# A change to a kernel

A Trainium2 kernel in raw Bass. Each change is traced through the code before it is run; then its result is given, and at the end why.

## The inputs

From the reference program:

~~~python
D_MODEL = 1024
BATCH = 1
SEQ = 256
DEPTH = 2
N_MIXERS = 2
N_META = 16
GRID_W = 64
NA_KH = 8
NA_KW = 16
NA_HEADS = 16
NA_HEAD_DIM = D_MODEL // NA_HEADS
DA_HEADS = 8
DA_HEAD_DIM = D_MODEL // (2 * DA_HEADS)
T5_BUCKETS = 32
T5_MAX_DIST = 128
Q_BLOCK = 128
D_FF = int(math.ceil(8 * D_MODEL / 3 / 128)) * 128
FFN_RES = 0.5
RMS_EPS = 1e-6
N_A_LAYERS = (DEPTH + 1) // 2
N_B_LAYERS = DEPTH // 2
DEPTH_2 = 1
MIX_WIDTH = D_MODEL
ATT_HEADS = 8
ATT_HEAD_DIM = 64
ATT_W = ATT_HEADS * ATT_HEAD_DIM
ROPE_DIM = ATT_HEAD_DIM // 4
ROPE_THETA = 500000.0
MOBA_BLOCK = 256
MOBA_TOPK = 3
Q_BLOCK_2 = 64
MLSTM_HEADS = 4
MLSTM_QK_DIM = 64
MLSTM_V_DIM = 128
ML_QK_W = MLSTM_HEADS * MLSTM_QK_DIM
ML_V_W = MLSTM_HEADS * MLSTM_V_DIM
MLSTM_CHUNK = 64
D_FF_2 = 4 * D_MODEL
EPS = 1e-6
IN_SPLITS = (ATT_W, ATT_W, ATT_W, ML_QK_W, ML_QK_W, ML_V_W, ML_V_W, MLSTM_HEADS, MLSTM_HEADS)
IN_WIDTH = 3 * ATT_W + 2 * ML_QK_W + 2 * ML_V_W + 2 * MLSTM_HEADS
_drawn_inputs = setup_inputs
def setup_inputs(seed=0):
    out = dict(first_inputs(seed))
    for name, value in second_inputs(seed + 1).items():
        if name != "x":
            out[name + "_2"] = value
    return out
def setup_inputs(seed=0):
    import zlib
    import numpy as np
    out = dict(_drawn_inputs(seed))
    spreads = {}
    factors = {'da_subln_g': 3.53,
     'g_mix_pre_2': 3.539,
     'b_igate_2': 64.0,
     'g_mlstm_out_2': 74.02,
     'g_mix_post_2': 16.738,
     'g_mlp_pre_2': 54.027,
     'g_mlp_post_2': 80.216}
    for name, (base, spread) in spreads.items():
        noise = np.random.default_rng([zlib.crc32(name.encode()), seed]).standard_normal(out[name].shape)
        drawn = base * np.exp(spread * noise) if base else spread * noise
        out[name] = __import__('jax').numpy.asarray(drawn.astype(out[name].dtype))
    for name, factor in factors.items():
        out[name] = (out[name] * factor).astype(out[name].dtype)
    return out
~~~

## The kernel

This version passes the check below. Parts that the changes do not touch are left out, as marked.

~~~python
import math
from contextlib import ExitStack
import numpy as np
import concourse.bass as bass
from concourse import mybir
ALU = mybir.AluOpType
ACT = mybir.ActivationFunctionType
AX_X = mybir.AxisListType.X
F32 = mybir.dt.float32
F32R = mybir.dt.float32r
I32 = mybir.dt.int32
P = 128
D = 1024
DC = D // P
NX = 256
NM = 16
NT = NX + NM
FF = 2816
FC = FF // P
FF2 = 4096
EPS = 1e-6
SCALE = 0.125
GRID_W, GRID_H, NA_KH, NA_KW = 64, 4, 8, 16
# ... lines 24 to 28 left out
PANEL_COLS = 256
CW = PANEL_COLS
SLOTS = 4
FFN_PARTS = ((0, 6), (6, 5), (11, 6), (17, 5))
MLP_PARTS = ((0, 8), (8, 8), (16, 8), (24, 8))
FULL = 8
G_NORM = 0
G_NA_BQKV = 96
G_NA_BO = 120
# ... lines 38 to 40 left out
G_MLP_POST = 152
G_MLSTM = 160
G_SUBLN = 164
G_COLS = 165
SUBS = [
    (0, 8, 0.5, NT, NT), (16, 24, 1.0, NT, NT), (32, 40, 0.5, NT, NT),
    (48, 56, 0.5, NT, NT), (64, 72, 1.0, NT, NX), (80, 88, 0.5, NX, NX),
    (G_MIX_PRE, G_MIX_POST, 1.0, NX, NX), (G_MLP_PRE, G_MLP_POST, 1.0, NX, NX),
]
NA, DA, MIX, MLP = 1, 4, 6, 7
# ... lines 51 to 62 left out
        self.p0, self.a0, self.panels, self.groups = panel, group, panels, groups
# ... lines 64 to 73 left out
    for panels, groups in shapes:
# ... lines 75 to 77 left out
PHASES = phases()
# ... lines 79 to 87 left out
    ph = PHASES[phase_index]
# ... lines 89 to 92 left out
def program(nc, A, out):
    with ExitStack() as ctx:
        def sem(name):
            return ctx.enter_context(nc.semaphore(name))
        start = (nc.sbuf_base + 63) // 64 * 64
        cursor = [start]
        def sb(name, shape, dt=F32, at=None):
            cur = cursor if at is None else at
            t = nc.alloc_sbuf_tensor_at(name, shape, dt, offset=cur[0])
            cur[0] += (4 * int(np.prod(shape[1:])) + 63) // 64 * 64
            return t
        w_lo = sb("w_lo", [P, SLOTS, FULL * CW], F32R, [cursor[0]])
        raw = sb("raw", [P, SLOTS, FULL * CW])
        w_hi = sb("w_hi", [P, SLOTS, FULL * CW], F32R)
# ... lines 107 to 111 left out
        y_at = cursor[0]
        y = sb("y", [P, DC, NT])
        z = sb("z", [P, 2, 2, 2, NT])
        z_at = cursor[0] - 8 * NT * 4
        sq_at = cursor[0]
# ... lines 117 to 119 left out
        sd = sb("sd", [P, NT])
        floor = sb("floor", [P, NT])
        gains = sb("gains", [P, G_COLS])
        ident = sb("ident", [P, P])
# ... lines 124 to 127 left out
        row_recip = sb("row_recip", [P, 32])
# ... lines 129 to 132 left out
        stat = sb("stat", [P, 4, 16])
        na_mask = sb("na_mask", [P, GRID_W])
        region = cursor[0]
        bias_at = region + 2 * FC * NT * 4
        end = bias_at + 32 * NT * 4
# ... lines 138 to 142 left out
        mlp_hi = sb("mlp_hi", [P, FF2 // P, NX], F32R, c)
        mlp_lo = sb("mlp_lo", [P, FF2 // P, NX], F32R, c)
# ... lines 145 to 150 left out
        cosined = sb("cosined", [P, DC, NX], F32, c)
        c = [x_hi_at]
        na_probs = sb("na_probs", [P, 16, NT], F32, c)
        c = [sq_at]
        gathered = sb("gathered", [P, 2, 2, P], F32, c)
        c = [x_lo_at]
        da_mix = sb("da_mix", [P, 2, NT], F32, c)
        da_turned = sb("da_turned", [P, 2, 3 * P], F32, c)
# ... lines 159 to 166 stand in the diff
        rpb_in = sb("rpb_in", [16, BAND_ROWS, BAND_W], F32, c)
        meta_in = sb("meta_in", [16, NM], F32, c)
        bands = sb("bands", [16, BANDS], F32, c)
        assert c[0] <= z_at
        c = [end]
        line = sb("line", [8, 2 * NT - 1 - NM], F32, c)
        assert c[0] <= nc.sbuf_usable_end
        c = [region]
        proj = sb("proj", [P, 24, NT], F32, c)
        v_rows = sb("v_rows", [P, 2, D], F32, c)
        v_meta = sb("v_meta", [NM, D], F32, c)
# ... lines 178 to 226 left out
        acc = ctx.enter_context(nc.psum_tensor("acc", [P, 2, 2, 512], F32))
        aux = ctx.enter_context(nc.psum_tensor("aux", [P, 4, 512], F32))
        acc_flat = acc[:, :, :, :].rearrange("p a b n -> p (a b) n")
# ... lines 230 to 236 left out
        w_lo_ready = sem("w_lo_ready")
        panel_used = sem("panel_used")
        acc_free = sem("acc_free")
        x_hi_ready = sem("x_hi_ready")
        x_ready = sem("x_ready")
        h_ready = sem("h_ready")
        half_done = sem("half_done")
        spread_ready = sem("spread_ready")
        h_scaled = sem("h_scaled")
# ... lines 246 to 248 left out
        sd_ready = sem("sd_ready")
# ... lines 250 to 254 left out
        hid_ready = sem("hid_ready")
# ... lines 256 to 271 left out
        lam_full = sem("lam_full")
        lam_step = sem("lam_step")
        lam_exp = sem("lam_exp")
        mix_full = sem("mix_full")
        gate_full = sem("gate_full")
# ... lines 277 to 287 stand in the diff
            mixers[k] = {n: sem(f"{tag}_{n}") for n in (
                "proj", "v_turned", "vm_turned", "v_copied", "v_copied_act", "vm_copied", "scores", "logits", "probs", "turned",
                "turned_copied", "turned_rest", "pv", "evicted", "stats", "weighted", "mixed", "o_step", "o_turned", "sd")}
        meta_scores = sem("meta_scores")
        meta_step = sem("meta_step")
# ... lines 293 to 325 left out
        def rows(w):
            return w.rearrange("(k p) n -> p k n", p=P)
        def source(phase_index, i, j):
            k, second = divmod(phase_index, 2)
            k0, nk = parts_of(phase_index)[j]
            if k in (NA, DA, MIX):
                first = {NA: A["na_w_qkv"][0], DA: A["da_w_qkv"][0], MIX: A["w_in_2"][0]}[k]
                last = {NA: A["na_w_o"][0], DA: A["da_w_o"][0], MIX: A["w_out_2"][0]}[k]
                if second:
                    return rows(last)[:, :, bass.ds(i * 4 * CW + j * CW, CW)]
# ... lines 336 to 342 stand in the diff
                return rows(A["ffn_w_down"][layer, half])[:, k0:k0 + nk, bass.ds(i * CW, CW)]
            w = A["ffn_w_up" if j % 2 else "ffn_w_gate"][layer, half]
            return rows(w)[:, :, bass.ds(i * 2 * CW + (j // 2) * CW, CW)]
        def attention_units(k):
            units = []
            if k == NA:
                for u in range(32):
                        t, hd = u // 2 % 2, u // 4 * 2 + u % 2
                        q = slice(64 * (hd % 2), 64 * (hd % 2) + 64)
                        o = acc_flat[:, 2 * t + hd // 8, 64 * (hd % 8):64 * (hd % 8) + 64]
# ... lines 353 to 365 left out
        def da_unit(u):
            t, hd, half = u // 16, u // 2 % 8, u % 2
# ... lines 368 to 377 left out
        V_SRC = {NA: list(range(16, 24)), DA: list(range(16, 24)), MIX: [8, 9, 10, 11, 16, 17, 18, 19]}
        def wait(eng, s, value):
            if isinstance(value, int) and value <= 0:
                return
            eng.wait_ge(s, value)
        block = ctx.enter_context(nc.Block())
        @block.sync
        def _(sp):
            def load(phase_index, i, j):
                ph = PHASES[phase_index]
                p = i * 4 + (ph.p0 + j)
# ... lines 389 to 395 stand in the diff
            sp.dma_start(gain_rows2[:, :], A["vectors"]).then_inc(in_full, 16)
            sp.dma_start(x_rows[:, :, :], A["x"][0].rearrange("(t p) d -> p t d", p=P)).then_inc(in_full, 16)
            sp.dma_start(meta_rows[:, :], A["meta_tokens"]).then_inc(in_full, 16)
            def tables_out():
                sp.wait_ge(bands_turned, 1)
                sp.dma_start(band_dram, bands[:, :]).then_inc(band_full, 16)
                sp.wait_ge(line_copied, 2)
                sp.dma_start(line_dram, line[:, :]).then_inc(line_full, 16)
# ... lines 404 to 410 left out
            def da_bias_in(hd):
                sp.dma_start(da_bias[:, hd, :, NM:NT],
                             bass.AP(line_dram.tensor, hd * reach, [[1, P], [P, 2], [1, NX]])).then_inc(da_bias_full, 16)
# ... lines 414 to 416 left out
            def value_blocks_in():
                sp.wait_ge(blocks_zeroed, 1)
                sp.wait_ge(mixers[NA]["vm_copied"], 1)
# ... lines 420 to 423 left out
            def between(n, panel):
# ... lines 425 to 427 left out
                if n == 5:
                    if panel == 0:
                        sp.wait_ge(line_full, 16)
                        sp.wait_ge(h_ready, DC * (NA + 2))
                    if panel < 8:
                        da_bias_in(panel)
                if n == 11 and panel == 0:
                    sp.wait_ge(h_ready, DC * (DA + 2))
                    for dst, src in ((causal[:, :], A["causal"]), (causal_t[:, :], A["causal_t"]),
                                     (rotate[:, :], A["rotate"]), (pick[:, :], A["pick"]), (freq[:, :], A["freq"]),
                                     (pos_i[:, :], A["positions_2"][0].partition_broadcast(P)),
                                     (tail[:, :, :], rows(A["w_in_2"][0])[:, :, 3072:3080])):
                        sp.dma_start(dst, src).then_inc(mix_full, 16)
# ... lines 441 to 446 stand in the diff
                    for i in range(2, 5):
                        for j in range(4):
                            load(n, i, j)
                            if i > 2:
                                diagonals_in(4 * i + j - 12)
                        if i == 2:
                            tables_out()
                            sp.wait_ge(band_full, 16)
                            for t in range(2):
                                sp.dma_start(na_bias[:, :, t, 0:NM],
                                             band_dram[:, BANDS - NM:BANDS].partition_broadcast(P)).then_inc(mask_full, 16)
                    first = 5
                if n in (1, 5, 11):
                    for panel in range(ph.panels):
                        load(n, panel // 4, panel % 4)
                        between(n, panel)
                elif bodies - first > 1:
                    with sp.Fori(first, bodies) as i:
                        for j in range(4):
                            load(n, i, j)
                elif bodies > first:
                    for j in range(4):
                        load(n, first, j)
                for j in range(ph.panels % 4):
# ... lines 471 to 482 stand in the diff
        @block.tensor
        def _(pe):
            def product(o, wh, wl, xh, xl, first, last):
                nc.tensor.matmul(o, wh, xh, start=first, stop=False)
                nc.tensor.matmul(o, wh, xl, start=False, stop=False)
                return nc.tensor.matmul(o, wl, xh, start=False, stop=last)
            def chunk(o, slot, q, xh, xl, k, first, last):
                for m in range(2):
                    w = slice(q * CW + m * P, q * CW + m * P + P)
                    mm = product(o[:, m, :], w_hi[:, slot, w], w_lo[:, slot, w], xh[:, k, :], xl[:, k, :], first, last)
                return mm
            def panel(n, i, j, free, o, chunks, first, last, rhs_hi, rhs_lo, wait_rhs, halfway=None, at=4, inside=None):
                p = i * 4 + (PHASES[n].p0 + j)
                pe.wait_ge(w_lo_ready, p + 1)
                if free is not None:
                    wait(pe, acc_free, free)
                for q, k in enumerate(chunks):
# ... lines 500 to 504 left out
                    mm = chunk(o[:, :, 0:rhs_hi.shape[2]], (PHASES[n].p0 + j) % SLOTS, q, rhs_hi, rhs_lo, k,
                               first and q == 0, last and q == len(chunks) - 1)
                mm.then_inc(panel_used, 1)
            def last_panel(k_, free, chunks, only, rhs_hi, rhs_lo):
# ... lines 509 to 514 left out
                for m in range(2):
                    for q, k in enumerate(chunks):
# ... lines 517 to 519 left out
                        mm = product(acc[:, 1, m, 0:tokens], w_hi[:, p % SLOTS, w], w_lo[:, p % SLOTS, w], rhs_hi[:, k, :],
# ... lines 521 to 523 left out
            def first_panels(k_, tokens):
                n = 2 * k_
                ph = PHASES[n]
                for k in range(DC):
# ... lines 528 to 538 left out
                    for j in range(2):
                        for m in range(2):
                            w = slice(k * CW + m * P, k * CW + m * P + P)
                            mm = nc.tensor.matmul(banks(n, 0, j)[:, m, 0:tokens], w_hi[:, (ph.p0 + j) % SLOTS, w],
# ... lines 543 to 579 left out
            def from_heads(k_, tokens):
# ... lines 581 to 586 left out
                last_panel(k_, ph.a0 + 2, range(8), True, x_hi[:, :, 0:tokens], x_lo[:, :, 0:tokens])
            def down(k_, units_before, rhs_hi, rhs_lo, parts, chunks_per_unit):
                n = 2 * k_ + 1
                ph = PHASES[n]
                def ready(k):
                    if k % chunks_per_unit == 0:
                        pe.wait_ge(hid_ready, units_before + k // chunks_per_unit + 1)
                for g in range(4):
                    for j, (k0, nk) in enumerate(parts):
                        if (g, j) == (3, 3):
                            last_panel(k_, None, range(k0, k0 + nk), False, rhs_hi, rhs_lo)
# ... lines 598 to 603 stand in the diff
                for half in range(2):
                    mm = nc.tensor.matmul(ps_sum[:, 0:tokens], ones[:, :], sq_sum[:, half, 0:tokens],
                                          start=half == 0, stop=half == 1)
                mm.then_inc(sum_ready, 1)
            def sum_most(k_, tokens):
                pe.wait_ge(sq_added, additions(2 * k_ + 1) + 3)
                pe.wait_ge(sd_ready, 2 * k_ + 1)
# ... lines 611 to 623 left out
            def turn_values(k, b):
# ... lines 625 to 631 left out
                for c in (2 * b, 2 * b + 1):
# ... lines 633 to 641 left out
                    for t in range(2):
                        tr = nc.tensor.transpose(aux[:, b, NX * (c % 2) + P * t:NX * (c % 2) + P * t + P],
                                                 proj[:, src, P * t:P * t + P], ident[:, :])
                tr.then_inc(s["v_turned"], 1)
                if b == 3 and k != MIX:
                    pe.wait_ge(s["v_copied"], 2)
                    for c, src in enumerate(V_SRC[k]):
                        tr = nc.tensor.transpose(aux[0:NM, c // 4, P * (c % 4):P * (c % 4) + P],
                                                 proj[:, src, NX:NT], ident[:, :])
                    tr.then_inc(s["vm_turned"], 1)
            def attention(k, between=None):
# ... lines 653 to 655 left out
                for step in range(n + 2):
# ... lines 657 to 666 left out
                    if step < n:
                        u = step
                        q, kk, w, bias, v0, vw, nb, rest, o = units[u]
# ... lines 670 to 874 left out
            for k in range(8):
# ... lines 876 to 878 left out
                if k == NA:
                    s = mixers[NA]
                    def meta_part(step):
                        if step == 2:
                            for hd in range(16):
                                q = slice(64 * (hd % 2), 64 * (hd % 2) + 64)
                                mm = nc.tensor.matmul(
# ... lines 886 to 888 left out
                        if step == 6:
                            pe.wait_ge(meta_step, 5)
                            for g in range(2):
                                tr = nc.tensor.transpose(acc_flat[:, 3, NM * g:NM * g + NM], meta_probs[:, 8 * g:8 * g + 8, :],
                                                         ident[0:NM, 0:NM])
                            tr.then_inc(meta_turn, 1)
                        if step == 8:
                            pe.wait_ge(meta_copied, 1)
                            pe.wait_ge(blocks_full, 16 * 16)
                            for g in range(2):
                                mm = nc.tensor.matmul(acc_flat[0:NM, 1 + 2 * g, :], meta_turned[:, g, :], v_blocks[:, g, :],
# ... lines 900 to 908 left out
                if k == MIX:
# ... lines 910 to 916 left out
                    for t in range(2):
                        nc.tensor.transpose(cols[:, 4 * t:4 * t + 4], gate[6][:, P * t:P * t + P], ident[0:4, 0:4])
                        tr = nc.tensor.transpose(cols[:, 8 + 4 * t:12 + 4 * t], gate[10][:, P * t:P * t + P], ident[0:4, 0:4])
                    tr.then_inc(cols_turned, 1)
                    pe.wait_ge(s["v_copied_act"], 2)
                    for step in range(5):
                        if step < 4:
                            hd = step
                            wait(pe, ml_w, hd - 1)
# ... lines 926 to 938 left out
                        if step >= 1:
                            hd = step - 1
                            pe.wait_ge(ml_w, hd + 1)
                            o = acc_flat[:, hd, :]
# ... lines 943 to 945 left out
                                             start=True, stop=False)
                            nc.tensor.matmul(o[:, NX:NX + P + 1], wt[:, hd % 2, NX:3 * P], v_ml[:, 1, hd, 0:P + 1],
                                             start=False, stop=True).then_inc(ml_pv, 1)
                    attention(k, rope_part)
                    turn_heads(k, False)
# ... lines 951 to 970 stand in the diff
                if isinstance(i, int):
                    n, local = next_panel(n, i * 4 + j)
                    i, j = divmod(local, 4)
                ph = PHASES[n]
                slot = (ph.p0 + j) % SLOTS
                size = parts_of(n)[j % 4][1] * CW // pieces
                w = slice(piece * size, piece * size + size)
                if piece == 0:
                    act.wait_ge(raw_full[slot], (i + ((ph.p0 + j) // 4 + 1)) * 16)
                ins = nc.scalar.activation(w_hi[:, slot, w], raw[:, slot, w], ACT.Copy)
                if piece == pieces - 1:
                    ins.then_inc(w_hi_ready, 1)
            def square(event, pair, src, tokens, bias=None):
                if pair == 0:
                    wait(act, sum_ready, event)
# ... lines 986 to 990 left out
                if bias is None:
                    nc.scalar.activation(dst, src, ACT.Square).then_inc(sq_ready, 1)
                else:
                    nc.scalar.activation(dst[:, 0, :], src[:, 0, :], ACT.Square, bias=bias[0])
                    nc.scalar.activation(dst[:, 1, :], src[:, 1, :], ACT.Square, bias=bias[1]).then_inc(sq_ready, 1)
            def square_half(k, m):
# ... lines 997 to 1003 left out
                bias = gains[:, G_NA_BO + 6 + m:G_NA_BO + 7 + m] if k == NA else 0.0
# ... lines 1005 to 1010 left out
            def deviation(k, tokens):
                act.wait_ge(sum_ready, 2 * k + 2)
                act.wait_ge(rstd_ready, 2 * k + 1)
                nc.scalar.activation(sd[:, 0:tokens], ps_post[:, 0:tokens], ACT.Sqrt, bias=eps[:, 0:1], scale=1.0 / D)\
                    .then_inc(sd_ready, 1)
                if k < MLP:
                    nc.scalar.activation(floor[:, 0:tokens], ps_post[:, 0:tokens], ACT.Identity, bias=eps[:, 1:2],
                                         scale=EPS / D).then_inc(floor_ready, 1)
            def deviation_in(k, tokens):
                if k == 0:
                    act.wait_ge(sum_ready, 1)
                    nc.scalar.activation(floor[:, 0:tokens], ps_sum[:, 0:tokens], ACT.Sqrt, bias=eps[:, 0:1], scale=1.0 / D)\
                        .then_inc(sd_ready, 1)
                else:
                    act.wait_ge(variance_ready, k)
                    nc.scalar.activation(floor[:, 0:tokens], floor[:, 0:tokens], ACT.Sqrt).then_inc(sd_ready, 1)
            def high_part(k, c):
                g0, _, _, tokens, _ = SUBS[k]
                act.wait_ge(h_ready, DC * k + c + 1)
                nc.scalar.activation(x_hi[:, c, 0:tokens], h[:, c, 0:tokens], ACT.Copy,
                                     scale=gains[:, g0 + c:g0 + c + 1]).then_inc(x_hi_ready, 1)
            def split_first(behind):
                tokens = SUBS[0][3]
                for c in range(DC):
                    high_part(0, c)
                behind()
                for pair in range(4):
                    square(0, pair, h[:, 2 * pair:2 * pair + 2, 0:tokens], tokens)
            def boundary(k):
                tokens = SUBS[k][4]
# ... lines 1041 to 1048 stand in the diff
                    if c % 2:
                        high(n, 0, 2, c // 2, 4)
                        square(n, c // 2, h[:, c - 1:c + 1, 0:tokens], tokens)
                high(n, 0, 3)
                deviation_in(k + 1, tokens)
                if k + 1 not in (NA, DA, MIX, MLP):
                    load_table(ACT.Silu)
            def bodies(n, step):
                ph = PHASES[n]
                total = ph.panels // 4
                loop_to = total if n % 2 == 0 and n // 2 not in (NA, DA, MIX) else 1
# ... lines 1060 to 1068 left out
                for j in range(ph.panels % 4):
                    step(total, j)
            def output_steps(n, k):
                tokens = SUBS[k][4]
                groups_of = PHASES[n].panels // PHASES[n].groups
                last = PHASES[n].panels - 1
                def step(i, j):
# ... lines 1076 to 1082 stand in the diff
                        square(2 * k + 1, g, acc[:, g % 2, :, 0:tokens], tokens, bias)
                    if local <= last - 2:
                        high(n, i, j + 2)
# ... lines 1086 to 1092 stand in the diff
                s = mixers[k]
                units = attention_units(k)
                n = len(units)
                for u in range(n + 1):
                    if between is not None:
                        between(u)
                    if u < n:
                        w = units[u][2]
                        act.wait_ge(s["logits"], u + 1)
                        wait(act, s["turned"], u - 1)
                        nc.scalar.activation(probs[:, u % 2, 0:w], logits[:, u % 2, 0:w], ACT.Exp, scale=-1.0,
                                             bias=neg_max[:, u:u + 1], accum_out=row_sums[:, u:u + 1])\
                            .then_inc(s["probs"], 1)
                    if u >= 1 and units[u - 1][7]:
                        v = u - 1
                        act.wait_ge(s["turned_copied"], v + 1)
                        wait(act, s["pv"], v - 1)
                        nc.scalar.activation(turned[0:NM, v % 2, 2 * P:3 * P], aux[0:NM, 2 + v % 2, 2 * P:3 * P],
                                             ACT.Copy).then_inc(s["turned_rest"], 1)
            def na_attention(between):
                s = mixers[NA]
                for u in range(4, 32):
                    between(u)
                    if u == 4:
                        act.wait_ge(panel_used, PHASES[2 * NA].p0 + 12)
                    na_exp(u)
            def na_exp(u):
# ... lines 1120 to 1123 left out
                    nc.scalar.activation(na_prob(u), logits[:, u % 2, :], ACT.Exp, scale=-1.0,
                                         bias=neg_max[:, u:u + 1], accum_out=row_sums[:, u:u + 1]).then_inc(s["probs"], 1)
            def da_exp(step):
                s = mixers[DA]
                for u in (2 * step, 2 * step + 1):
# ... lines 1129 to 1131 left out
                    nc.scalar.activation(da_probs[:, u % 4, :], logits[:, u % 2, :], ACT.Exp, scale=-1.0,
                                         bias=neg_max[:, u:u + 1], accum_out=row_sums[:, u:u + 1])\
                        .then_inc(s["probs"], 1)
            def da_attention():
                s = mixers[DA]
                def evict(idx):
# ... lines 1138 to 1140 left out
                    squares = sq[:, :, :, :].rearrange("p a b n -> p (a b n)")
# ... lines 1142 to 1213 left out
            for k in range(8):
# ... lines 1215 to 1217 left out
                if k in (NA, DA, MIX):
                    s = mixers[k]
                    def step(i, j):
# ... lines 1221 to 1234 left out
                        if k == NA:
                            a = i * 4 + (ph.a0 + j)
                            act.wait_ge(acc_free, a + 1)
                            for m in range(2):
                                col = (2 - i) * 8 + 2 * j + m
                                ins = nc.scalar.activation(
                                    proj[:, col, :], z[:, j % 2, 0, m, :], ACT.Identity,
                                    bias=gains[:, G_NA_BQKV + col:G_NA_BQKV + col + 1])
# ... lines 1243 to 1256 left out
                    if k == DA:
                        da_attention()
                        nc.scalar.activation(stat[:, 1, :], stat[:, 0, :], ACT.Sqrt, bias=eps[:, 0:1],
                                             scale=1.0 / P).then_inc(s["sd"], 1)
                        for c in range(8):
                            act.wait_ge(s["o_turned"], c + 1)
                            nc.scalar.activation(x_hi[:, c, 0:NX], aux[:, c % 4, 0:NX], ACT.Copy,
                                                 scale=gains[:, G_SUBLN:G_SUBLN + 1]).then_inc(x_hi_ready, 1)
                    if k == MIX:
                        for hd in range(4):
# ... lines 1267 to 1269 left out
                            nc.scalar.activation(ex[:, hd % 2, 0:NX], ex[:, hd % 2, 0:NX], ACT.Exp,
                                                 bias=r_col[:, 0, hd:hd + 1])
                            nc.scalar.activation(ex[:, hd % 2, NX:3 * P], ex[:, hd % 2, NX:3 * P], ACT.Exp,
                                                 bias=r_col[:, 1, hd:hd + 1]).then_inc(ml_exp, 1)
                        attention(k)
                        act.wait_ge(ml_norm, 5)
                        nc.scalar.activation(stat[:, 1, 0:8], stat[:, 0, 0:8], ACT.Sqrt, bias=eps[:, 0:1],
                                             scale=1.0 / P).then_inc(s["sd"], 1)
                        high(n, 2, 5)
                        for c in range(8):
# ... lines 1280 to 1285 left out
                            nc.scalar.activation(x_hi[:, c, 0:NX], src, ACT.Copy).then_inc(x_hi_ready, 1)
# ... lines 1287 to 1296 left out
                else:
                    before = ffns.index(k) * FC // 2
                    def step(i, j):
                        split(n, i, j)
                        a, u, unit = i * 4 + (ph.a0 + j), j // 2, i * 2 + (before + j // 2)
                        if j % 2 == 0:
                            act.wait_ge(acc_free, a + 1)
                            nc.scalar.activation(z[:, u, 0, :, 0:tokens], z[:, u, 0, :, 0:tokens], ACT.Silu)\
                                .then_inc(silu_ready, 1)
                        else:
                            act.wait_ge(hidf_ready, unit + 1)
                            nc.scalar.activation(hid_hi[:, bass.ds(i * 4 + (j // 2) * 2, 2), 0:tokens],
                                                 z[:, u, 1, :, 0:tokens], ACT.Copy).then_inc(hid_hi_ready, 1)
# ... lines 1310 to 1322 stand in the diff
                if isinstance(i, int):
                    n, local = next_panel(n, i * 4 + j)
                    i, j = divmod(local, 4)
                ph = PHASES[n]
                slot = (ph.p0 + j) % SLOTS
                w = slice(0, parts_of(n)[j % 4][1] * CW)
                dve.wait_ge(w_hi_ready, i * 4 + (ph.p0 + j + 1))
                nc.vector.tensor_tensor(w_lo[:, slot, w], raw[:, slot, w], w_hi[:, slot, w].bitcast(F32), ALU.subtract)\
                    .then_inc(w_lo_ready, 1)
            def reciprocal(k, tokens):
                dve.wait_ge(sd_ready, 2 * k + 1)
                nc.vector.reciprocal(rstd[:, 0, 0:tokens], floor[:, 0:tokens]).then_inc(rstd_ready, 1)
                dve.wait_ge(rstd_ready, max(2 * k, 1))
            def low_part(k, c):
                g0, _, _, tokens, _ = SUBS[k]
                dve.wait_ge(x_hi_ready, SPLIT_IN[k] + c + 1)
                nc.vector.scalar_tensor_tensor(
                    out=x_lo[:, c, 0:tokens], in0=h[:, c, 0:tokens], scalar=gains[:, g0 + c:g0 + c + 1],
                    in1=x_hi[:, c, 0:tokens].bitcast(F32), op0=ALU.mult, op1=ALU.subtract).then_inc(x_ready, 1)
            def add_squares(event, pair, tokens):
                dve.wait_ge(sq_ready, squares_before(event) + pair + 1)
                wait(dve, sq_added, additions(event) + pair - 1)
                nc.vector.tensor_tensor(sq_sum[:, :, 0:tokens], sq_sum[:, :, 0:tokens], sq[:, pair % 2, :, 0:tokens],
                                        ALU.add).then_inc(sq_added, 1)
# ... lines 1347 to 1352 left out
            def scale_h(k, c0, c1):
                tokens = SUBS[k][4]
                s = sd[:, 0:tokens].unsqueeze(1).broadcast_to([P, c1 - c0, tokens])
                nc.vector.tensor_tensor(h[:, c0:c1, 0:tokens], h[:, c0:c1, 0:tokens], s, ALU.mult).then_inc(scaled_ready, c1 - c0)
            def add_y(k, c0, c1):
                tokens = SUBS[k][4]
                dve.wait_ge(scaled_ready, DC * k + c1)
                nc.vector.tensor_tensor(h[:, c0:c1, 0:tokens], h[:, c0:c1, 0:tokens], y[:, c0:c1, 0:tokens], ALU.add)\
                    .then_inc(h_ready, c1 - c0)
            def residual(k):
                tokens = SUBS[k][4]
                for m in range(2):
                    dve.wait_ge(sq_ready, squares_before(2 * k + 1) + 4 + m)
                    ins = scaled_y(k, 6 + m, acc[:, 1, m, 0:tokens], tokens)
                ins.then_inc(acc_free, 1)
                dve.wait_ge(sd_ready, 2 * k + 2)
                scale_h(k, 0, 1)
                add_y(k, 0, 1)
                scale_h(k, 1, 2)
                add_y(k, 1, 2)
                if k < MLP:
                    low_part(k + 1, 0)
                for q in range(1, 4):
# ... lines 1376 to 1384 stand in the diff
                    if k < MLP:
                        low_part(k + 1, 2 * q - 1)
                if k == MLP:
                    return
                low_part(k + 1, 6)
                low_part(k + 1, 7)
                low(2 * k + 2, 0, 2)
                for pair in range(1, 4):
                    add_squares(2 * k + 2, pair, SUBS[k + 1][3])
                low(2 * k + 2, 0, 3)
            def variance(k, tokens):
                dve.wait_ge(sum_ready, 2 * k + 1)
                dve.wait_ge(floor_ready, k)
                nc.vector.scalar_tensor_tensor(out=floor[:, 0:tokens], in0=ps_sum[:, 0:tokens], scalar=1.0 / D,
                                               in1=floor[:, 0:tokens], op0=ALU.mult, op1=ALU.add).then_inc(variance_ready, 1)
            def unscale_h(k, part):
                tokens = SUBS[k][3]
                if part == 0:
                    nc.vector.reciprocal(rstd[:, 1, 0:tokens], sd[:, 0:tokens]).then_inc(rstd_ready, 1)
# ... lines 1404 to 1409 left out
                nc.vector.tensor_tensor(h[:, c, 0:tokens], h[:, c, 0:tokens], spread(1, tokens), ALU.mult)\
                    .then_inc(h_scaled, 1)
# ... lines 1412 to 1428 left out
            def evacuate(n, i, j, tokens, dst, p, factor=None):
                dve.wait_ge(panel_used, p + 1)
# ... lines 1431 to 1436 left out
                ins.then_inc(acc_free, 1)
            def bodies(n, step):
# ... lines 1439 to 1450 left out
                for j in range(ph.panels % 4):
                    step(total, j)
            def output_steps(n, k):
                ph = PHASES[n]
                tokens = SUBS[k][4]
                groups_of = ph.panels // ph.groups
# ... lines 1457 to 1463 stand in the diff
                            ins = scaled_y(k, 2 * g + m, acc[:, g % 2, m, 0:tokens], tokens)
                        ins.then_inc(acc_free, 1)
                    if local <= last - 2:
                        low(n, i, j + 2)
                    if local == last - 2 and k < MLP:
                        low(n, i, j + 3)
                        low(n, i, j + 4)
                    if k == 0 and local in (4, 6, 9, 11):
# ... lines 1472 to 1478 stand in the diff
                dve.wait_ge(bias_full[g], 16 * 16)
                dve.wait_ge(mask_full, 16 * 3)
                for hd in range(4 * g, 4 * g + 4):
                    b = na_bias[:, hd, :, NM:NT].rearrange("p t (y x) -> p t y x", y=4)
                    nc.vector.tensor_tensor(b, b, na_mask[:, :].unsqueeze(1).unsqueeze(1).broadcast_to([P, 2, 4, GRID_W]),
                                            ALU.add).then_inc(masked, 2)
# ... lines 1485 to 1490 left out
            def attention(k, between=None):
# ... lines 1492 to 1494 left out
                for u in range(n + 1):
                    if between is not None:
                        between(u)
                    if u < n:
                        q, kk, w, bias, v0, vw, nb, rest, o = units[u]
                        dve.wait_ge(s["scores"], u + 1)
                        wait(dve, s["probs"], u - 1)
# ... lines 1502 to 1519 left out
            def da_logits(u):
                s = mixers[DA]
                q, kk, bias = da_unit(u)
# ... lines 1523 to 1723 left out
            for k in range(8):
# ... lines 1725 to 1909 left out
                elif k == MLP:
                    def step(i, j):
# ... lines 1912 to 1917 left out
                        dve.wait_ge(acc_free, a + 1)
                        zz = z[:, j % 2, 0, :, 0:NX]
                        nc.vector.scalar_tensor_tensor(out=z[:, j % 2, 1, :, 0:NX], in0=zz, scalar=0.0, in1=zz,
                                                       op0=ALU.max, op1=ALU.mult).then_inc(hidf_ready, 1)
                        dve.wait_ge(hid_hi_ready, u + 1)
                        dst = bass.ds(i * 8 + 2 * j, 2)
                        nc.vector.tensor_tensor(mlp_lo[:, dst, :], z[:, j % 2, 1, :, 0:NX], mlp_hi[:, dst, :].bitcast(F32),
                                                ALU.subtract).then_inc(hid_ready, 1)
                    bodies(n, step)
                else:
                    before = ffns.index(k) * FC // 2
                    def step(i, j):
# ... lines 1930 to 1935 left out
                        if j % 2:
                            dve.wait_ge(silu_ready, unit + 1)
                            dve.wait_ge(acc_free, a + 1)
                            up = z[:, u, 1, :, 0:tokens]
                            nc.vector.tensor_tensor(up, up, z[:, u, 0, :, 0:tokens], ALU.mult).then_inc(hidf_ready, 1)
                            dve.wait_ge(hid_hi_ready, unit + 1)
                            dst = bass.ds(i * 4 + (j // 2) * 2, 2)
                            nc.vector.tensor_tensor(hid_lo[:, dst, 0:tokens], up, hid_hi[:, dst, 0:tokens].bitcast(F32),
                                                    ALU.subtract).then_inc(hid_ready, 1)
                    bodies(n, step)
# ... lines 1946 to 1955 stand in the diff
                for pair in range(1, 3):
                    pool.wait_ge(sq_ready, squares_before(event) + pair + 1)
                    wait(pool, sq_added, additions(event) + pair - 1)
                    nc.gpsimd.tensor_tensor(sq_sum[:, :, 0:tokens], sq_sum[:, :, 0:tokens],
                                            sq[:, pair % 2, :, 0:tokens], ALU.add).then_inc(sq_added, 1)
                pool.wait_ge(sq_added, additions(event) + 2)
                nc.gpsimd.tensor_tensor(sq_sum[:, 0, 0:tokens], sq_sum[:, 0, 0:tokens], sq_sum[:, 1, 0:tokens],
                                        ALU.add).then_inc(sq_added, 1)
            for k in range(8):
# ... lines 1965 to 1973 left out
                if k == MIX:
# ... lines 1975 to 1983 left out
                                            ALU.subtract).then_inc(tail_step, 1)
                    pool.wait_ge(rope_sin, 2)
                    pool.wait_ge(acc_free, PHASES[2 * k].a0 + 12)
                    for m in range(4):
# ... lines 1988 to 1994 stand in the diff
    nf = np.maximum(n, 1).astype(np.float32)
    large = 8 + (np.log(nf / np.float32(8)) / np.float32(math.log(16)) * np.float32(8)).astype(np.int32)
    large = np.minimum(large, 15)
    return np.where(rel > 0, 16, 0) + np.where(n < 8, n, large)
def shape_constants():
# ... lines 2000 to 2002 left out
    first = np.clip(col - NA_KW // 2, 0, GRID_W - NA_KW)
    inside = (col[None, :] >= first[:, None]) & (col[None, :] < first[:, None] + NA_KW)
# ... lines 2005 to 2028 left out
def kernel(**inputs):
# ... lines 2030 to 2035 left out
    A = {name: nc.dram_tensor(f"in_{name}", a.shape, mybir.dt.from_np(a.dtype), kind="ExternalInput").ap()
# ... lines 2037 to 2041 left out
~~~

## The check

Each version is built for the chip and then run in the instruction-level simulator with its race detector on. The run must end, and the outputs must be finite and agree with the reference within bounds. A version can fail by a data race, a semaphore race, a deadlock, NaN or inf, wrong values, a read of memory that it has not written, or a refusal by the build. The simulator fills memory that was never written with NaN and refuses most reads of bytes that still belong to an earlier tile. The race detector takes semaphore waits and drains, with what follows from them, as order. Queue order serves between TensorE's matmuls and transposes, except in the row-tile case below; on another engine it does not order a compute instruction's write after an earlier compute instruction's read, whatever the distance. It also counts as data races, when nothing orders them, two engines on one PSUM bank and 32-partition quadrant, reads included; two matmuls from different row tiles of one tiling mode into one bank and quadrant; and two Pool instructions in which different Q7 cores both read or both write the same 16 partitions, the cores being counted from each operand's start partition. A wait on an engine's compute instruction covers its earlier compute instructions. Most reads of SBUF or PSUM bytes last written under another tensor's name are refused, padding included.

## Change 1, to the kernel above

~~~diff
--- before.py
+++ after.py
@@ -159,8 +159,15 @@
         c = [z_at + 2 * NT * 4]
         da_probs = sb("da_probs", [P, 4, NT], F32, c)
         assert c[0] <= z_at + 8 * NT * 4
-        c = [region]
+        c = [region + 2 * (FF2 // P) * NX * 4]
         out_rows = sb("out_rows", [P, 2, D], F32, c)
+        scaled_rows = sb("scaled_rows", [P, 2, D], F32, c)
+        assert c[0] <= end
+        c = [y_at]
+        gain_wide = sb("gain_wide", [P, D], F32, c)
+        assert c[0] <= z_at
+        c = [sq_at]
+        squares = sb("squares", [P, 512], F32, c)
         c = [y_at]
         onehot = sb("onehot", [32, 2 * NT - 1 - NM], F32, c)
         table = sb("table", [32, 8], F32, c)
@@ -277,11 +284,15 @@
         table_loaded = sem("table_loaded")
         floor_ready = sem("floor_ready")
         variance_ready = sem("variance_ready")
-        sd_turned = sem("sd_turned")
-        rows_ready = sem("rows_ready")
         out_turned = sem("out_turned")
         out_copied = sem("out_copied")
-        out_copied_dve = sem("out_copied_dve")
+        gain_full = sem("gain_full")
+        quarter_done = sem("quarter_done")
+        quarter_square = sem("quarter_square")
+        quarter_scaled = sem("quarter_scaled")
+        row_bias = sem("row_bias")
+        row_sd = sem("row_sd")
+        row_rstd = sem("row_rstd")
         out_full = sem("out_full")
         mixers = {}
         for k, tag in ((NA, "na"), (DA, "da"), (MIX, "mix")):
@@ -336,7 +347,7 @@
                 return rows(first)[:, :, bass.ds(i * -1024 + (2048 + j * CW), CW)]
             if k == MLP:
                 if second:
-                    return rows(A["w_down_2"][0])[:, k0:k0 + nk, bass.ds(i * CW, CW)]
+                    return rows(A["w_down_2"][0])[:, bass.ds(i * 8 + 2 * j, 2), :]
                 return rows(A["w_up_2"][0])[:, :, bass.ds(i * 4 * CW + j * CW, CW)]
             layer, half = divmod([0, 2, 3, 5].index(k), 2)
             if second:
@@ -389,7 +400,8 @@
                 slot = (ph.p0 + j) % SLOTS
                 nk = parts_of(phase_index)[j][1]
                 wait(sp, panel_used, p - 3)
-                sp.dma_start(raw[:, slot, 0:nk * CW].rearrange("p (k n) -> p k n", n=CW),
+                width = D if phase_index == 2 * MLP + 1 else CW
+                sp.dma_start(raw[:, slot, 0:nk * CW].rearrange("p (k n) -> p k n", n=width),
                              source(phase_index, i, j)).then_inc(raw_full[slot], 16)
             sp.dma_start(ident[:, :], A["ident"]).then_inc(in_full, 16)
             sp.dma_start(gain_rows[:, :], A["norm_g"].rearrange("l j (c p) -> (l j c) p", p=P)).then_inc(in_full, 16)
@@ -441,6 +453,10 @@
             for n, ph in enumerate(PHASES):
                 bodies = ph.panels // 4
                 first = 0
+                if n == 2 * MLP + 1:
+                    sp.wait_ge(h_ready, DC * (MIX + 2))
+                    sp.dma_start(gain_wide[:, :], A["vectors"][G_MLP_POST - 96:G_MLP_POST - 96 + DC, :]
+                                 .rearrange("c p -> (c p)").partition_broadcast(P)).then_inc(gain_full, 16)
                 if n == 0:
                     for j in range(8):
                         load(n, j // 4, j % 4)
@@ -471,12 +487,9 @@
                     load(n, bodies, j)
                 if n == 2 * NA + 1:
                     value_blocks_in()
-            for b in range(2):
-                for t in range(2):
-                    if t == 1 and b == 1:
-                        sp.wait_ge(out_copied_dve, 1)
-                    else:
-                        sp.wait_ge(out_copied, 2 * b + t + 1)
+            for t in range(2):
+                for b in range(2):
+                    sp.wait_ge(out_copied, 2 * t + b + 1)
                     sp.dma_start(out[0, P * t:P * t + P, 512 * b:512 * b + 512], out_rows[:, t, 512 * b:512 * b + 512])\
                         .then_inc(out_full, 16)
             sp.wait_ge(out_full, 64)
@@ -598,6 +611,41 @@
                         else:
                             panel(n, g, j, ph.a0 + g - 1 if j == 0 else None, acc[:, g % 2, :, :], range(k0, k0 + nk), j == 0,
                                   j == 3, rhs_hi, rhs_lo, ready if g == 0 else lambda k: None)
+            def row_products(slot, kk, k, t, b, first, last):
+                o = aux[:, 2 * t + b, :]
+                w = slice(D * kk + 512 * b, D * kk + 512 * b + 512)
+                tok = slice(P * t, P * t + P)
+                nc.tensor.matmul(o, mlp_hi[:, k, tok], w_hi[:, slot, w], start=first, stop=False)
+                nc.tensor.matmul(o, mlp_hi[:, k, tok], w_lo[:, slot, w], start=False, stop=False)
+                return nc.tensor.matmul(o, mlp_lo[:, k, tok], w_hi[:, slot, w], start=False, stop=last)
+            def rows_of_h(t):
+                for c in range(DC):
+                    tr = nc.tensor.transpose(acc_flat[:, 2 * t + c // 4, P * (c % 4):P * (c % 4) + P],
+                                             h[:, c, P * t:P * t + P], ident[:, :])
+                tr.then_inc(out_turned, 1)
+            def down_rows(units_before):
+                ph = PHASES[2 * MLP + 1]
+                for p in range(ph.panels):
+                    slot = (ph.p0 + p) % SLOTS
+                    last = p == ph.panels - 1
+                    pe.wait_ge(w_lo_ready, ph.p0 + p + 1)
+                    pe.wait_ge(hid_ready, units_before + p + 1)
+                    if last:
+                        pe.wait_ge(acc_free, ph.a0)
+                        pe.wait_ge(h_scaled, 4 * MLP)
+                        rows_of_h(0)
+                        for t in range(2):
+                            for b in range(2):
+                                for kk in range(2):
+                                    mm = row_products(slot, kk, 2 * p + kk, t, b, False, kk == 1)
+                                mm.then_inc(quarter_done, 1)
+                    else:
+                        for kk in range(2):
+                            for t in range(2):
+                                for b in range(2):
+                                    mm = row_products(slot, kk, 2 * p + kk, t, b, p == 0 and kk == 0, False)
+                        mm.then_inc(panel_used, 1)
+                rows_of_h(1)
             def sum_all(k_, tokens):
                 pe.wait_ge(sq_added, additions(2 * k_) + 3)
                 wait(pe, sd_ready, 2 * k_)
@@ -951,20 +999,9 @@
                 if k in (NA, DA, MIX):
                     from_heads(k, tokens_out)
                 elif k == MLP:
-                    down(k, 4 * FC // 2, mlp_hi[:, :, :], mlp_lo[:, :, :], MLP_PARTS, 2)
+                    down_rows(4 * FC // 2)
                 else:
                     down(k, ffns.index(k) * FC // 2, hid_hi[:, :, 0:tokens], hid_lo[:, :, 0:tokens], FFN_PARTS, 2)
-            pe.wait_ge(sd_ready, 16)
-            for t in range(2):
-                tr = nc.tensor.transpose(aux[:, 1, P * t:P * t + P], sd[:, P * t:P * t + P], ident[:, :])
-            tr.then_inc(sd_turned, 1)
-            for c in range(8):
-                pe.wait_ge(h_ready, DC * 8 + c + 1)
-                for t in range(2):
-                    tr = nc.tensor.transpose(acc[:, t, c // 4, P * (c % 4):P * (c % 4) + P], h[:, c, P * t:P * t + P],
-                                             ident[:, :])
-                    if c % 4 == 3:
-                        tr.then_inc(out_turned, 1)
         @block.scalar
         def _(act):
             def high(n, i, j, piece=0, pieces=1):
@@ -1041,8 +1078,6 @@
                 square_half(k, 0)
                 square_half(k, 1)
                 deviation(k, tokens)
-                if k == MLP:
-                    return
                 n = 2 * k + 2
                 for c in range(DC):
                     high_part(k + 1, c)
@@ -1076,7 +1111,7 @@
                     local = 4 * i + j
                     if local == 1:
                         load_table(ACT.Sqrt)
-                    if (local + 1) % groups_of == 0 and local < last:
+                    if (local + 1) % groups_of == 0 and local < last and k < MLP:
                         g = local // groups_of
                         act.wait_ge(panel_used, PHASES[n].p0 + local + 1)
                         bias = [gains[:, b:b + 1] for b in range(G_NA_BO + 2 * g, G_NA_BO + 2 * g + 2)] if k == NA else None
@@ -1086,7 +1121,7 @@
                     if local == last - 2 and k < MLP:
                         high(n, i, j + 3)
                         high(n, i, j + 4)
-                    if local == last:
+                    if local == last and k < MLP:
                         boundary(k)
                 bodies(n, step)
             def attention(k, between=None):
@@ -1310,13 +1345,16 @@
                     bodies(n, step)
                 output_steps(n + 1, k)
             for t in range(2):
-                act.wait_ge(out_turned, t + 1)
-                act.wait_ge(rows_ready, 1)
-                nc.scalar.activation(out_rows[:, t, 0:512], acc[:, t, 0, :], ACT.Copy, scale=row_recip[:, t:t + 1])\
-                    .then_inc(out_copied, 1)
-            act.wait_ge(out_turned, 3)
-            nc.scalar.activation(out_rows[:, 0, 512:D], acc[:, 0, 1, :], ACT.Copy, scale=row_recip[:, 0:1])\
-                .then_inc(out_copied, 1)
+                for b in range(2):
+                    q = 2 * t + b
+                    act.wait_ge(quarter_done, q + 1)
+                    wait(act, quarter_square, q)
+                    nc.scalar.activation(squares[:, :], aux[:, q, :], ACT.Square, accum_out=stat[:, 0, q:q + 1])\
+                        .then_inc(quarter_square, 1)
+                act.wait_ge(quarter_square, 2 * t + 2)
+                act.wait_ge(row_bias, t + 1)
+                nc.scalar.activation(stat[:, 2, t:t + 1], stat[:, 0, 2 * t + 1:2 * t + 2], ACT.Sqrt,
+                                     bias=stat[:, 1, t:t + 1], scale=1.0 / D).then_inc(row_sd, 1)
         @block.vector
         def _(dve):
             def low(n, i, j):
@@ -1376,9 +1414,6 @@
                     scale_h(k, 2 * q, 2 * q + 2)
                     if k < MLP and q > 1:
                         low_part(k + 1, 2 * q - 2)
-                    if k == MLP and q == 1:
-                        dve.wait_ge(sd_turned, 1)
-                        nc.vector.reciprocal(row_recip[:, 0:2], aux[:, 1, 0:2 * P:P]).then_inc(rows_ready, 1)
                     if q == 3:
                         dve.wait_ge(acc_free, PHASES[2 * k + 1].a0 + 4)
                     add_y(k, 2 * q, 2 * q + 2)
@@ -1457,7 +1492,7 @@
                 last = ph.panels - 1
                 def step(i, j):
                     local = 4 * i + j
-                    if (local + 1) % groups_of == 0 and local < last:
+                    if (local + 1) % groups_of == 0 and local < last and k < MLP:
                         g = local // groups_of
                         dve.wait_ge(sq_ready, squares_before(2 * k + 1) + g + 1)
                         for m in range(2):
@@ -1472,7 +1507,7 @@
                         mask_bias((4, 6, 9, 11).index(local))
                     if k > 0 and k not in (NA, DA, MIX) and 4 <= local < 9:
                         unscale_h(k, local - 4)
-                    if local == last:
+                    if local == last and k < MLP:
                         residual(k)
                 bodies(n, step)
             def mask_bias(g):
@@ -1946,10 +1981,28 @@
                 if k == 0:
                     dve.wait_ge(line_full, 16)
                 output_steps(n + 1, k)
-            dve.wait_ge(out_turned, 4)
-            dve.wait_ge(rows_ready, 1)
-            nc.vector.tensor_scalar(out_rows[:, 1, 512:D], acc[:, 1, 1, :], row_recip[:, 1:2], None, ALU.mult)\
-                .then_inc(out_copied_dve, 1)
+            dve.wait_ge(gain_full, 16)
+            for t in range(2):
+                for b in range(2):
+                    q = 2 * t + b
+                    half = slice(512 * b, 512 * b + 512)
+                    dve.wait_ge(quarter_done, q + 1)
+                    if b == 1:
+                        dve.wait_ge(quarter_square, 2 * t + 1)
+                        nc.vector.tensor_scalar(stat[:, 1, t:t + 1], stat[:, 0, 2 * t:2 * t + 1], 1.0 / D, EPS,
+                                                ALU.mult, ALU.add).then_inc(row_bias, 1)
+                    nc.vector.tensor_tensor(scaled_rows[:, t, half], aux[:, q, :], gain_wide[:, half], ALU.mult)\
+                        .then_inc(quarter_scaled, 1)
+                dve.wait_ge(row_sd, t + 1)
+                nc.vector.reciprocal(stat[:, 3, t:t + 1], stat[:, 2, t:t + 1]).then_inc(row_rstd, 1)
+                dve.wait_ge(row_rstd, t + 1)
+                dve.wait_ge(out_turned, t + 1)
+                dve.wait_ge(quarter_scaled, 2 * t + 2)
+                for b in range(2):
+                    half = slice(512 * b, 512 * b + 512)
+                    nc.vector.scalar_tensor_tensor(out=out_rows[:, t, half], in0=scaled_rows[:, t, half],
+                                                   scalar=stat[:, 3, t:t + 1], in1=acc_flat[:, 2 * t + b, :],
+                                                   op0=ALU.mult, op1=ALU.add).then_inc(out_copied, 1)
         @block.gpsimd
         def _(pool):
             def add_squares(event, tokens):
@@ -1988,7 +2041,8 @@
                         for c in (m, 4 + m):
                             nc.gpsimd.tensor_tensor(cosined[:, c, :], proj[:, c, 0:NX], cosine[:, :], ALU.mult)\
                                 .then_inc(rope_cos, 1)
-                add_squares(2 * k + 1, SUBS[k][4])
+                if k < MLP:
+                    add_squares(2 * k + 1, SUBS[k][4])
 def t5_buckets():
     rel = np.arange(-(NT - 1), NX)
     n = np.abs(rel)
~~~

### Trace

1. The diff, in order.
 - Allocations: `out_rows` moves past the MLP hidden buffers. New are `scaled_rows`, `gain_wide` at `y_at` and `squares` at `sq_at`.
 - Semaphores: `sd_turned`, `rows_ready` and `out_copied_dve` go. `gain_full`, `quarter_*` and `row_*` come.
 - `source`/`load`, phase 15: two full-width K chunks per panel.
 - SP: gain DMA before phase 15, and stores in (t, b) order.
 - PE: `row_products`, `rows_of_h` and `down_rows` use all four `aux` banks, then `acc_flat` for h; the old tail is removed.
 - ACT: no `boundary` or group squares for MLP; new Square and Sqrt tail.
 - DVE: no `residual` or `scaled_y` for MLP; new tail.
 - Pool: `add_squares` is skipped for k == 7.

2. Space. `end` is region + 2·22·272·4 + 32·272·4 = region + 82688. `out_rows` starts at region + 2·32·256·4 = region + 65536, and 8192 + 8192 more gives region + 81920, so the assert holds with 768 bytes left. `gain_wide` takes 4096 bytes of `y` (8·272·4 = 8704). `squares` takes 2048 bytes at `sq_at`.

3. Weight panels. Panel p = 4i + j loads chunks `i * 8 + 2 * j` and the next, so p = 0 gives 0,1; p = 7 gives 14,15; p = 15 gives 30,31. The view has `nk * CW` = 2048 elements as 2 × 1024, and `w = slice(D * kk + 512 * b, ...)` picks the matching halves. The splits in `high` and `low` still cover 2048 columns. Is each hidden chunk ready? DVE unit i*4+j writes `bass.ds(i * 8 + 2 * j, 2)`, the same pair, and `pe.wait_ge(hid_ready, units_before + p + 1)` covers it.

4. Slot recycling. `mm.then_inc(panel_used, 1)` follows panels 0 to 14 of phase 15. The last panel gives none, but no later load waits on it. The loader's wait is `p - 3`, so panel 15 needs only panel 11 of the phase. ACT no longer waits on `panel_used` for group results of this phase. No cycle arises.

5. Accumulation. At p = 0, kk = 0 each of the four aux banks gets `start=True` once, later ones False, and the last product for (t, b) at p = 15 has `stop` on kk == 1. Each quarter owns a whole bank, so no `first_mm` clears another group. Does an earlier reader still hold aux? The variance read of `ps_sum` precedes, on DVE, the signals that bring `hid_ready` to 45, and DVE waits on `floor_ready` for the ACT read of `ps_post`. The definitions of those names and of `banks` are left out. The old `down` waited on `a0 - 1` for `acc[:, 0]`, which fits late groups alternating in `acc`.

6. h rows. `rows_of_h(0)` writes acc banks 0 and 1, `rows_of_h(1)` banks 2 and 3. `pe.wait_ge(acc_free, ph.a0)` drains the groups of phase 14. `pe.wait_ge(h_scaled, 4 * MLP)` is 28, four multiplications for each k from 1 to 7; part of `unscale_h` and its mixer calls are left out, but the count fits. After it h is the true residual, as the new formula needs.

7. Gain. `SP` waits `h_ready` ≥ DC·(MIX+2) = 64, which is eight initial increments plus seven residuals. The last `add_y` read of `y` has therefore finished before the DMA overwrites it. The source rows 56 to 63 of `vectors` are the eight chunks that become gain columns 152 to 159, flattened as c·128 + p. DVE waits `gain_full` 16 before reading. The wait in SP cannot block, since phase 14 loads have been issued and residual(6) does not need phase 15 weights.

8. Arithmetic of the tail. ACT accumulates the squares of quarter 2t in `stat[:, 0, 2t]`. DVE forms `/D + EPS` in `stat[:, 1, t]` after `quarter_square` ≥ 2t+1. ACT takes the square root of quarter 2t+1's sum/D plus that bias, after `quarter_square` 2t+2 and `row_bias` t+1. DVE inverts it, and `scaled_rows * rstd + h` is the sandwich-normalised output with factor 1.0. Values are right when ordered. The waits run both ways, ACT to DVE and back, without a loop: `row_bias` needs only the first square of t.

9. PSUM readers of a quarter. PE raises `quarter_done` to 1 after bank 0 is complete. ACT: `act.wait_ge(quarter_done, q + 1)`, then `wait(act, quarter_square, q)`, which at q = 0 is no wait, then Square reads `aux[:, 0, :]` over 128 partitions. DVE at t = 0, b = 0: `dve.wait_ge(quarter_done, q + 1)`, then at once `tensor_tensor(scaled_rows[:, t, half], aux[:, q, :], ...)`. Is there an order between the two reads? The only extra DVE wait, `quarter_square` ≥ 2t+1, stands under `if b == 1`. ACT waits on nothing that DVE raises before that Square. The reads of bank 0 in all four quadrants are unordered.

10. The same question for the other trips. At q = 1 DVE waits `quarter_square` ≥ 1, the square of bank 0, and then reads bank 1, while ACT's Square of bank 1 has only `quarter_done` ≥ 2 and its own earlier square behind it. Unordered again. At q = 2 ACT has passed `row_bias` ≥ 1, which DVE raised before reading bank 1, so it says nothing of bank 2; DVE waits just `quarter_done` ≥ 3. At q = 3 DVE waits for square 3 of four, that of bank 2. All four banks are shared by two readers with no order.

11. Does read against read count? The Trainium skill's PSUM page says ScalarE and VectorE on one bank and quadrant at once raise a collision, reads against reads included, and that colliding reads mostly return wrong data. The check counts this as a data race. The old path had the order: DVE waited `sq_ready` for ACT's square before `scaled_y` read the same acc banks. The new tail lacks that wait for the matching quarter.

12. Remaining places. `squares` reuses the bytes of `sq`, but the last `sq` readers lead to the phase 14 sum on PE and thence to `quarter_done`. The acc reads in the final `scalar_tensor_tensor` follow `out_turned` t+1, while PE writes the other pair of banks. Each store waits for its own `out_copied` count, all four raised by DVE in order.

13. Weighing. Layout, counts, values and liveness hold. The ACT Square and the DVE gain multiply on one aux bank are ordered by nothing in any of the four quarters, and both are released by the same increment. The forecast is a data race on a PSUM bank.

Verdict before the run: it fails with a data race (chance of passing: 4 in 100).

### Result

The version failed with a data race.

~~~text
PsumBankConflict: PSUM bank conflict (core 0): Activation READ(aux) and the earlier DVE READ(aux) both use PSUM bank 4, partitions 0-31, and nothing orders them: the earlier instruction is DVE instruction #1210 and engine Activation is only synchronized with DVE instructions through #1209.
Prior Instruction I-13513 : DVE TensorTensor wait:S[quarter_done]>=1 out=[dt.float32@scaled_rows_90_set:[[2048, 128], [1, 512]]] in=[dt.float32@aux_set:[[2048, 128], [1, 512]], dt.float32@gain_wide_91_set:[[1024, 128], [1, 512]]] op=AluOpType.mult  update:S[quarter_scaled]++1
Current Instruction I-11208 : ACT Activation wait:S[quarter_done]>=1 out=[dt.float32@squares_92_set:[[512, 128], [1, 512]], dt.float32@stat_73_set:[[64, 128], [1, 1]]] in=[dt.float32@aux_set:[[2048, 128], [1, 512]], 0, 1, 0] func=ActivationFunctionType.Square  update:S[quarter_square]++1
~~~

## Trying a fix

Steps 9 and 10 found this: bank 4 is `aux[:, 0, :]`, DVE I-13513 and ACT I-11208 each wait only for `quarter_done` >= 1. DVE's multiply must follow ACT's Square of the same quarter, so its wait belongs on `quarter_square` >= q + 1, for all four quarters.

~~~diff
--- before.py
+++ after.py
@@ -1987,5 +1987,5 @@
                     q = 2 * t + b
                     half = slice(512 * b, 512 * b + 512)
-                    dve.wait_ge(quarter_done, q + 1)
+                    dve.wait_ge(quarter_square, q + 1)
                     if b == 1:
                         dve.wait_ge(quarter_square, 2 * t + 1)
~~~

ACT raises `quarter_square` to q + 1 only after `quarter_done` >= q + 1 and its read of bank q, so the new wait orders both PE's writes and that read before the multiply. No cycle arises: Square 2t + 1 does not need `row_bias` t + 1, and Square 2 needs only `row_bias` 1, which DVE raises after two squares. The remaining risk is a fault in the tail that the early stop hid, or in left-out lines. Chance of passing: 88 in 100.

The patched version passed the check.

The run confirms that waiting for `quarter_square` ≥ q + 1 orders the two reads of each `aux` bank; the patched version was not run on a chip. The patch cures the fault and keeps the row-wise tail. It gives up letting `row_bias` start before Square 2t + 1 ends, and the wait under `if b == 1` is now redundant. Making each Square wait for `quarter_scaled` ≥ q + 1 would order the same pair the other way.

## Why change 1 failed

The deciding rule is in the check and in the Trainium skill's PSUM page: two engines on one bank and quadrant must be ordered, reads included. Before the change DVE's `sq_ready` wait protected the group reads of `acc`; the new tail had no such wait for the same quarter. On a chip overlapping reads risk `PSUM_COLLISION` and mostly wrong data. No chip run is shown for this kernel.

The trace in hindsight. Step 9 decided it: it set ACT's Square beside DVE's multiply on `aux[:, 0, :]` and saw that the `quarter_square` wait stands only under `if b == 1`. Step 10 carried the same gap to the other three quarters; the message shows only quarter 0, and the repaired wait covers all four.

The recounts hold: 82688 and 81920 bytes past `region`, 45 for the first hidden unit, 28 for `h_scaled`, 64 for `h_ready`.

Steps 5 and 6 rested partly on left-out lines, `banks` and part of `unscale_h` with its mixer calls. The patched version keeps the same layout, panel order, gain load and h transposes and passed, so in the simulator those doubts are settled.

To carry over. When a change lets two engines use one PSUM bank and 32-partition quadrant, even if both only read it after one matmul semaphore, check for each such bank and each loop trip that something orders the two accesses. A wait by one engine on the other's instruction there, or on a later compute instruction of that engine, does so; a wait for its read of the previous bank does not.
